# A change to a kernel

A Trainium2 kernel in raw Bass. Each change is traced through the code before it is run; then its result is given, and at the end why.

## The inputs

From the reference program:

~~~python
D_MODEL = 1024
BATCH = 1
SEQ = 1024
DEPTH = 1
GLA_HEADS = 4
GLA_DK = 128
GLA_DV = 256
GLA_KEY = GLA_HEADS * GLA_DK
GLA_VAL = GLA_HEADS * GLA_DV
GLA_GATE_RANK = 16
GLA_GATE_NORM = 16.0
GLA_CHUNK = 64
LRU_WIDTH = 1344
LRU_BLOCKS = 8
LRU_BW = LRU_WIDTH // LRU_BLOCKS
LRU_CONV = 4
LRU_C = 8.0
LRU_MIN_RAD = 0.9
LRU_MAX_RAD = 0.999
D_FF = 3 * D_MODEL
FFN_CONV = 3
EPS = 1e-6
D_PROJ = 2 * GLA_KEY + 2 * GLA_VAL + GLA_GATE_RANK + 2 * LRU_WIDTH + 2 * D_MODEL
kernel_name = "hybrid_gla_rglru_convffn"
_drawn_inputs = setup_inputs
def setup_inputs(seed: int = 0) -> dict:
    key = jax.random.key(seed)
    ks = jax.random.split(key, 24)
    L = DEPTH
    def nrm(k, shape, fan_in):
        return jax.random.normal(k, shape, jnp.float32) * (fan_in ** -0.5)
    def gain(k, shape):
        return 1.0 + 0.02 * jax.random.normal(k, shape, jnp.float32)
    def small(k, shape):
        return 0.01 * jax.random.normal(k, shape, jnp.float32)
    x = jax.random.normal(ks[0], (BATCH, SEQ, D_MODEL), jnp.float32)
    rad = jax.random.uniform(ks[13], (L, LRU_WIDTH), jnp.float32, LRU_MIN_RAD, LRU_MAX_RAD)
    lru_a_param = jnp.log(jnp.expm1(-jnp.log(rad)))
    return {
        "x": x,
        "attn_norm": gain(ks[1], (L, D_MODEL)),
        "w_in": nrm(ks[2], (L, D_MODEL, D_PROJ), D_MODEL),
        "gla_wf2": nrm(ks[3], (L, GLA_GATE_RANK, GLA_KEY), GLA_GATE_RANK),
        "gla_bf2": small(ks[4], (L, GLA_KEY)),
        "gla_onorm": gain(ks[5], (L, GLA_DV)),
        "gla_wo": nrm(ks[6], (L, GLA_VAL, D_MODEL), GLA_VAL),
        "lru_conv_w": nrm(ks[7], (L, LRU_CONV, LRU_WIDTH), LRU_CONV),
        "lru_conv_b": small(ks[8], (L, LRU_WIDTH)),
        "lru_wa": nrm(ks[9], (L, LRU_BLOCKS, LRU_BW, LRU_BW), LRU_BW),
        "lru_ba": small(ks[10], (L, LRU_WIDTH)),
        "lru_wx": nrm(ks[11], (L, LRU_BLOCKS, LRU_BW, LRU_BW), LRU_BW),
        "lru_bx": small(ks[12], (L, LRU_WIDTH)),
        "lru_a_param": lru_a_param,
        "lru_wo": nrm(ks[14], (L, LRU_WIDTH, D_MODEL), LRU_WIDTH),
        "w_out": nrm(ks[15], (L, D_MODEL, D_MODEL), D_MODEL),
        "ffn_norm": gain(ks[16], (L, D_MODEL)),
        "ffn_wup": nrm(ks[17], (L, D_MODEL, 2 * D_FF), D_MODEL),
        "ffn_conv_w": nrm(ks[18], (L, FFN_CONV, 2 * D_FF), FFN_CONV),
        "ffn_conv_b": small(ks[19], (L, 2 * D_FF)),
        "ffn_wdown": nrm(ks[20], (L, D_FF, D_MODEL), D_FF),
        "final_norm": gain(ks[21], (D_MODEL,)),
    }
def setup_inputs(seed=0):
    import zlib
    import numpy as np
    out = dict(_drawn_inputs(seed))
    spreads = {}
    factors = {'attn_norm': 3.349,
     'gla_bf2': 8.0,
     'gla_onorm': 7.852,
     'lru_conv_b': 6.166,
     'lru_ba': 64.0,
     'lru_bx': 64.0,
     'ffn_norm': 11.865,
     'ffn_conv_b': 23.237,
     'final_norm': 7.532}
    for name, (base, spread) in spreads.items():
        noise = np.random.default_rng([zlib.crc32(name.encode()), seed]).standard_normal(out[name].shape)
        drawn = base * np.exp(spread * noise) if base else spread * noise
        out[name] = __import__('jax').numpy.asarray(drawn.astype(out[name].dtype))
    for name, factor in factors.items():
        out[name] = (out[name] * factor).astype(out[name].dtype)
    return out
~~~

## The kernel

This version passes the check below. Parts that the changes do not touch are left out, as marked.

~~~python
from contextlib import ExitStack
import concourse.bass as bass
from concourse import mybir
F32 = mybir.dt.float32
F32R = mybir.dt.float32r
ALU = mybir.AluOpType
ACT = mybir.ActivationFunctionType
P = 128
D = 1024
S = 1024
KD = D // P
HALF = 512
EPS = 1e-6
HEADS, DK, DV, CHUNK = 4, 128, 256, 64
RANK = 16
PAIRS = S // P
GATE_NORM = 16.0
LW = 1344
BW = LW // 8
LT = 112
LTILES = LW // LT
LGROUPS = LTILES // 3
FF = 3 * D
FT = FF // P
C_Q = 0
C_K = C_Q + HEADS * DK
C_V = C_K + HEADS * DK
C_G = C_V + HEADS * DV
C_F = C_G + HEADS * DV
C_LX = C_F + RANK
C_LG = C_LX + LW
C_GA = C_LG + LW
C_GB = C_GA + D
U_F = 0
U_QKV0 = 1
U_HEAD = U_QKV0 + 4
U_G3 = U_HEAD + 6 * (HEADS - 1)
U_YA = U_G3 + 2
U_LRU = U_YA + 2 * KD
U_GB = U_LRU + 8 * LGROUPS
U_YB = U_GB + KD
U_OUT = U_YB + 2 * KD
U_UP = U_OUT + 2 * KD
U_DN = U_UP + 2 * FT
U_END = U_DN + 2 * FT
A_NORM, A_BF2, A_ONORM, A_FNORM, A_FB, A_W2 = 0, 8, 12, 14, 22, 70
N_A = A_W2 + 2 * FT
N_B = 4 * FT
L_W, L_B, L_BA, L_BX, L_AP = 0, 4 * LTILES, 5 * LTILES, 6 * LTILES, 7 * LTILES
N_L = 8 * LTILES
class Unit:
    def __init__(self, const, per=0, i=None, extra=(0, 0), apart=(0, 0)):
        self.const, self.per, self.i, self.extra, self.apart = const, per, i, extra, apart
    def __add__(self, n):
        return Unit(self.const + n, self.per, self.i, self.extra, self.apart)
    def value(self, const, per):
        return const if self.i is None else self.i * per + const
    def slot(self):
        return self.const % 2
    def done(self, n=1):
        return self.value(self.const + n, self.per)
    def loaded(self):
        return self.value(16 * (self.const // 2 + 1 + 3 * self.extra[0]), 8 * self.per + 48 * self.extra[1])
    def ps(self, n=0):
        return self.value(self.const // 2 + n - self.apart[0], self.per // 2 - self.apart[1])
def lru_unit(g, r):
    return Unit(U_LRU + r, 8, g, extra=(int(r >= 6), 1), apart=(int(r >= 8), 1))
def ffn_unit(j):
    apart = LGROUPS + 2 * KD
    return late_unit(U_UP + 2 * j, apart=apart) if isinstance(j, int) else late_unit(U_UP, 2, j, apart=apart)
def gb_uses(slot):
    return sum(1 for u in range(U_YB) if u % 2 == slot) - LGROUPS
def late_unit(const, per=0, i=None, apart=LGROUPS):
    return Unit(const, per, i, extra=(LGROUPS, 0), apart=(apart, 0))
class Order:
    def __init__(self, eng, sem):
        self.eng, self.sem, self.base, self.n = eng, sem, 0, 0
    def after(self, ins):
        ins.then_inc(self.sem, 1)
        self.n += 1
        self.eng.wait_ge(self.sem, self.base + self.n)
    def enter(self, i, per):
        self.saved = (self.base, self.n, per)
        self.base, self.n = i * per + (self.base + self.n), 0
    def leave(self, times):
        base, n, per = self.saved
        assert self.n == per, (self.n, per)
        self.base, self.n = base + n + per * times, 0
def build(nc, x, attn_norm, w_in, gla_wf2, gla_bf2, gla_onorm, gla_wo, lru_conv_w, lru_conv_b,
          lru_wa, lru_ba, lru_wx, lru_bx, lru_a_param, lru_wo, w_out, ffn_norm, ffn_wup,
          ffn_conv_w, ffn_conv_b, ffn_wdown, final_norm, out):
    ds = bass.ds
    ctx = ExitStack()
    with ctx:
        def sb(name, shape, dt=F32, scope=ctx):
            return scope.enter_context(nc.sbuf_tensor(name, shape, dt))
        def sem(name):
            return ctx.enter_context(nc.semaphore(name))
        vec_a = sb("vec_a", [P, N_A])
        vec_b = sb("vec_b", [P, N_B])
        vec_l = sb("vec_l", [LT, N_L])
        ident = sb("ident", [P, P])
        causal = sb("causal", [P, P])
        ones = sb("ones", [P, CHUNK])
        onorm_half = sb("onorm_half", [P, 2])
        sp2 = sb("sp2", [LT, LTILES])
        half_b = sb("half_b", [LT, 2 * LTILES])
        soft = sb("soft", [LT, 4, LTILES])
        sumsq = sb("sumsq", [P, 8])
        ms = sb("ms", [P, 8])
        rs = sb("rs", [P, 8])
        newton = sb("newton", [P, 8])
        wf_raw = sb("wf_raw", [RANK, HEADS * DK])
# ... lines 114 to 163 left out
        ya.close()
        lru = ExitStack()
        hl = sb("hl", [LT, LTILES, S], scope=lru)
        xc_hi = sb("xc_hi", [LT, 3, S], F32R, lru)
        xc_lo = sb("xc_lo", [LT, 3, S], F32R, lru)
        conv = sb("conv", [LT, S], scope=lru)
        la = sb("la", [LT, 3, S], scope=lru)
        lb = sb("lb", [LT, 3, S], scope=lru)
        lc = sb("lc", [LT, 3, S], scope=lru)
        lru.close()
        mg = ExitStack()
        hl_lo = sb("hl_lo", [LT, LTILES, S], F32R, mg)
        t_b = sb("t_b", [P, KD, S], scope=mg)
        m = sb("m", [P, KD, S], scope=mg)
# ... lines 178 to 206 left out
        pp = [ctx.enter_context(nc.psum_tensor(f"pp{i}", [P, 1024], F32)) for i in range(4)]
        at_ps, o_ps = pp[2][:, 0:P], pp[2][:, HALF:HALF + DV]
        tr_ps, ds_ps = pp[3][:, 0:P + DV], pp[3][:, HALF:2 * HALF]
        m_dram = nc.dram_tensor("m_scratch", [P, KD, S], F32, kind="Internal").ap()
        x2_dram = nc.dram_tensor("x2_scratch", [P, KD, S], F32, kind="Internal").ap()
        w_rounded = sem("w_rounded")
        w_split = sem("w_split")
        unit_done = sem("unit_done")
# ... lines 215 to 265 left out
        xc_split = sem("xc_split")
        ra_ready = sem("ra_ready")
        rx_ready = sem("rx_ready")
        ra_free = sem("ra_free")
        rx_free = sem("rx_free")
        lru_act = sem("lru_act")
        lru_out = sem("lru_out")
# ... lines 273 to 288 left out
        ps_free = [sem("ps_free0"), sem("ps_free1")]
# ... lines 290 to 292 left out
        def gla_q(t, p, c):
            return t[:, p * 256 + c * P:p * 256 + (c + 1) * P]
        def gla_q_tokens(t, p):
            return t[:, p * 256:p * 256 + 384].rearrange("a (c x) -> a c x", x=192)[:, :, 0:CHUNK]
        def q_chunks(t, c):
            return t[:, 0:PAIRS * 256].rearrange("a (p x) -> a p x", x=256)[
                :, :, c * 192:c * 192 + CHUNK]
        def chunks(t, c):
            return t[:, :].rearrange("a (p x) -> a p x", x=P)[:, :, c * CHUNK:(c + 1) * CHUNK]
        def f32(ap):
            return ap.bitcast(F32)
        def cols(src, c0, n):
            return src[0].rearrange("(k p) e -> p k e", p=P)[:, :, ds(c0, n)]
# ... lines 306 to 320 left out
            def load(u, src, rows=P, shape=None):
                if u.const >= 2:
                    sp.wait_ge(w_split, u.done(-1))
                    sp.sem_inc(slots_freed, 1)
                else:
                    sp.wait_ge(setup, 4)
                dst = w_raw[0:rows, u.slot(), :]
                if shape:
                    dst = dst[:, 0:shape[0] * shape[1]].rearrange("p (a b) -> p a b", b=shape[1])
                sp.dma_start(dst, src).then_inc(w_loaded[u.slot()], 16)
            def load_cols(u, w, c0, n=P):
                load(u, cols(w, c0, n), shape=(KD, n))
            load_cols(Unit(U_F), w_in, C_F)
            def load_qkv(u, h):
                load_cols(u, w_in, h * DK + C_Q)
                load_cols(u + 1, w_in, h * DK + C_K)
                load_cols(u + 2, w_in, h * DV + C_V)
                load_cols(u + 3, w_in, h * DV + (C_V + P))
            def load_g(u, h):
                load_cols(u, w_in, h * DV + C_G)
                load_cols(u + 1, w_in, h * DV + (C_G + P))
# ... lines 342 to 375 left out
            def load_rows(u0, w, nk):
                with sp.Fori(0, nk // 2) as kk:
                    for r in range(2):
                        load(Unit(u0 + r, 2, kk), w[0, ds(kk * (2 * P) + r * P, P), :])
# ... lines 380 to 426 left out
        def _(act):
            order = Order(act, act_order)
            fn = nc.scalar.activation
            def round_unit(u):
                act.wait_ge(w_loaded[u.slot()], u.loaded())
                if u.const >= 2:
                    act.wait_ge(unit_done, u.done(-1))
                fn(w_hi[:, u.slot(), :], w_raw[:, u.slot(), :], ACT.Copy).then_inc(w_rounded, 1)
            def rsqrt_seed(n0, n1, nth):
                act.wait_ge(ms_ready, nth)
                order.after(fn(rs[:, n0:n1], ms[:, n0:n1], ACT.Ln))
                fn(rs[:, n0:n1], rs[:, n0:n1], ACT.Exp, scale=-0.5).then_inc(rs0_ready, 1)
            def round_transposed(dst, xr, t, nth):
                act.wait_ge(xr_ready, nth)
                fn(dst[:, :, t * P:(t + 1) * P], xr[:, t % 2, :].rearrange("p (k c) -> p k c", c=P),
                   ACT.Copy).then_inc(xr_rounded, 1)
# ... lines 443 to 455 left out
            def gla_gate(u, h, d):
                act.wait_ge(unit_done, (u + d).done())
                fn(sg[:, d, :], pp[(u + d).slot()][:, :], ACT.Tanh, scale=0.5).then_inc(g_tanh, 1)
# ... lines 459 to 523 left out
            with act.Fori(0, KD) as c:
                u = Unit(U_YA, 2, c)
                round_unit(u + 1)
                act.wait_ge(unit_done, u.done())
                act.wait_ge(ps_free[(u + 1).slot()], (u + 1).ps())
                fn(t_a[:, :], pp[u.slot()][:, :], ACT.Tanh, scale=0.5).then_inc(ps_free[u.slot()], 1)
                round_unit(u + 2)
            act.wait_ge(m_stored, 16 * KD)
            with act.Fori(0, LGROUPS) as g:
                order.enter(g, 3)
                for r in range(6):
                    round_unit(lru_unit(g, r + 1))
                    if r >= 3:
                        u = lru_unit(g, r)
                        act.wait_ge(unit_done, u.done())
                        fn(hl[:, ds(g * 3 + (r - 3), 1), :].rearrange("p a s -> p (a s)"),
                           pp[u.slot()][0:LT, :], ACT.Gelu_apprx_tanh).then_inc(ps_free[u.slot()], 1)
                round_unit(lru_unit(g, 7))
                act.wait_ge(xc_split, g * 3 + 1)
                for o in range(3):
                    if o == 2:
                        round_unit_after_gates = lru_unit(g, 8)
                    act.wait_ge(ra_ready, g * 3 + (o + 1))
                    fn(la[:, o, :], pp[2][0:LT, :], ACT.Tanh, scale=0.5,
                       bias=half_b[:, ds(g * 3 + o, 1)]).then_inc(ra_free, 1)
                    act.wait_ge(rx_ready, g * 3 + (o + 1))
                    fn(lc[:, o, :], pp[3][0:LT, :], ACT.Tanh, scale=0.5,
                       bias=half_b[:, ds(g * 3 + (o + LTILES), 1)]).then_inc(rx_free, 1)
                    if o == 2:
                        round_unit(round_unit_after_gates)
                    act.wait_ge(ra_free, g * 3 + (o + 1))
                    order.after(fn(la[:, o, :], la[:, o, :], ACT.Tanh, scale=sp2[:, ds(g * 3 + o, 1)],
                                   bias=sp2[:, ds(g * 3 + o, 1)]))
                    fn(lb[:, o, :], la[:, o, :], ACT.Sqrt).then_inc(lru_act, 1)
            order.leave(LGROUPS)
            act.wait_ge(lru_out, LTILES)
            with act.Fori(0, KD // 2) as c:
                for r in range(2):
                    u = late_unit(U_GB + r, 2, c)
                    round_unit(u + 1)
                    act.wait_ge(unit_done, u.done())
                    fn(t_b[:, ds(c * 2 + r, 1), :].rearrange("p a s -> p (a s)"), pp[u.slot()][:, :],
                       ACT.Tanh, scale=0.5).then_inc(ps_free[u.slot()], 1)
            act.wait_ge(unit_done, U_YB)
            for k in range(LTILES):
                fn(hl_hi[:, k, :], hl[:, k, :], ACT.Copy).then_inc(hl_rounded, 1)
                if k == 3:
                    round_unit(late_unit(U_YB + 1))
            for r in range(1, 4):
                round_unit(late_unit(U_YB + r + 1))
            with act.Fori(1, KD // 2) as c:
                for r in range(4):
                    round_unit(late_unit(U_YB + r + 1, 4, c))
            def contract(raw, a_hi, nk, u0, scale, ready, nth, last):
                for half in range(2):
                    def step(kk, r, more=True):
                        k = kk * 2 + r
                        u = late_unit(u0 + half * nk + r, 2, kk) if not isinstance(kk, int) else \
                            late_unit(u0 + half * nk + 2 * kk + r)
                        if half == 0:
                            act.wait_ge(ready, k + 1)
                        act.wait_ge(unit_done, u.done(-1))
                        fn(a_hi[:, u.slot(), :], raw[:, ds(k, 1), half * HALF:(half + 1) * HALF].rearrange(
                            "p a s -> p (a s)"), ACT.Copy, scale=scale).then_inc(a_rounded, 1)
                        if more:
                            round_unit(u + 1)
# ... lines 590 to 632 left out
        def _(dve):
# ... lines 634 to 637 left out
            def split_unit(u):
                dve.wait_ge(w_rounded, u.done())
                tt(w_lo[:, u.slot(), :], w_raw[:, u.slot(), :], f32(w_hi[:, u.slot(), :]),
                   ALU.subtract).then_inc(w_split, 1)
            def rsqrt(n0, n1, width, sums, nth):
                dve.wait_ge(*sums)
                ts(ms[:, n0:n1], sumsq[:, n0:n1], 1.0 / width, EPS, ALU.mult, ALU.add).then_inc(ms_ready, 1)
                dve.wait_ge(ms_ready, nth)
                dve.wait_ge(rs0_ready, nth)
                after(tt(newton[:, n0:n1], rs[:, n0:n1], rs[:, n0:n1], ALU.mult))
                after(tt(newton[:, n0:n1], newton[:, n0:n1], ms[:, n0:n1], ALU.mult))
                after(ts(newton[:, n0:n1], newton[:, n0:n1], -0.5, 1.5, ALU.mult, ALU.add))
                after(tt(rs[:, n0:n1], rs[:, n0:n1], newton[:, n0:n1], ALU.mult))
            def norm_transposed(src, xn, xr, gain0, dst_hi, dst_lo, base):
                gain = vec_a[:, gain0:gain0 + KD].unsqueeze(2).broadcast_to([P, KD, P])
                def scale(t):
                    if t >= 2:
                        dve.wait_ge(xT_ready, base + t - 1)
                    ts(xn[:, t % 2, :], src[:, t, :], rs[:, t:t + 1], None, ALU.mult).then_inc(xn_ready, 1)
                scale(0)
                scale(1)
                for t in range(KD):
                    dve.wait_ge(xT_ready, base + t + 1)
                    tt(xr[:, t % 2, :].rearrange("p (k c) -> p k c", c=P),
                       pp[t % 4][:, :].rearrange("p (k c) -> p k c", c=P), gain, ALU.mult).then_inc(xr_ready, 1)
                    if t + 2 < KD:
                        scale(t + 2)
                    dve.wait_ge(xr_ready, base + t + 1)
                    dve.wait_ge(xr_rounded, base + t + 1)
                    tt(dst_lo[:, :, t * P:(t + 1) * P], xr[:, t % 2, :].rearrange("p (k c) -> p k c", c=P),
                       f32(dst_hi[:, :, t * P:(t + 1) * P]), ALU.subtract).then_inc(xT_split, 1)
                dve.wait_ge(xT_split, base + KD)
            dve.wait_ge(vecs_T, 3)
            copy(vec_a[:, :], pp[0][:, 0:N_A]).then_inc(vecs, 1)
            copy(vec_b[:, :], pp[1][:, 0:N_B]).then_inc(vecs, 1)
            copy(vec_l[:, :], pp[2][0:LT, 0:N_L]).then_inc(vecs, 1)
            dve.wait_ge(vecs, 3)
            ts(onorm_half[:, :], vec_a[:, A_ONORM:A_FNORM], 0.5, None, ALU.mult)
# ... lines 676 to 683 left out
            for n in (13, 11, 9, 7, 5, 3, 1):
                after(tt(poly, poly, z, ALU.mult))
                after(ts(poly, poly, 1.0 / n, None, ALU.add))
            after(tt(poly, poly, s, ALU.mult))
            after(ts(z, vec_l[:, L_AP:N_L], 0.0, 2.0, ALU.max, ALU.mult))
            after(stt(sp2[:, :], poly, 4.0, z, ALU.mult, ALU.add))
            rsqrt(0, 4, D, (squared, 4), 1)
            rsqrt(4, 8, D, (squared, 8), 2)
            norm_transposed(x_in, xn1, xr1, A_NORM, h_hi, h_lo, 0)
            split_unit(Unit(U_F))
            for t in (q_hi, q_lo):
                nc.vector.memset(f32(t[:, :]), 0.0)
            for t in (kt_hi, kt_lo):
                nc.vector.memset(f32(t[:, :, :]), 0.0)
            split_unit(Unit(U_QKV0))
            dve.wait_ge(rows_loaded, 16 * 13)
            dve.wait_ge(unit_done, 1)
            after(copy(f_hi[:, :], pp[0][0:RANK, :]))
            tt(f_lo[:, :], pp[0][0:RANK, :], f32(f_hi[:, :]), ALU.subtract).then_inc(ps_free[0], 1)
            def forget_weights(h):
                part = wf_raw[:, ds(h * DK, DK)]
                after(copy(wf_hi[:, :], part))
                tt(wf_lo[:, :], part, f32(wf_hi[:, :]), ALU.subtract).then_inc(wf_ready, 1)
            def gla_qkv(u, h, final):
                bias = vec_a[:, ds(h + A_BF2, 1)]
                dve.wait_ge(z_abs, h + 1)
                ts(cum[:, :], pp[2][:, :], bias, 0.0, ALU.add, ALU.min).then_inc(z_free, 1)
                dve.wait_ge(z_free, h + 1)
                dve.wait_ge(sp_ready, h + 1)
# ... lines 713 to 719 left out
                tt(ks[:, :].rearrange("p (n c) -> p n c", c=CHUNK),
                   by_chunk[:, :, CHUNK - 1:CHUNK].broadcast_to([P, S // CHUNK, CHUNK]), by_chunk,
                   ALU.subtract).then_inc(bdiff_ready, 1)
                split_unit(u + 1)
                if final:
# ... lines 725 to 727 left out
                dve.wait_ge(gates_ready, h * 3 + 1)
                dve.wait_ge(unit_done, u.done())
                stt(g1[:, :], pp[u.slot()][:, :], DK ** -0.5, g1[:, :], ALU.mult, ALU.mult).then_inc(ps_free[u.slot()], 1)
                dve.wait_ge(qk_rounded, h * 2 + 1)
# ... lines 732 to 745 left out
            def gla_final(h):
                for d, ps in ((0, pp[3]), (1, pp[2])):
                    dve.wait_ge(oT_ready, h * 2 + (d + 1))
                    stt(og_raw[:, ds(h * 2 + d, 1), :].rearrange("p a s -> p (a s)"), ps[:, :],
                        onorm_half[:, d:d + 1], sg[:, d, :], ALU.mult, ALU.mult).then_inc(og_ready, 1)
            def gla_gate(u, h, d):
                dve.wait_ge(g_tanh, h * 2 + (d + 1))
                stt(sg[:, d, :], sg[:, d, :], 1.0, pp[(u + d).slot()][:, :], ALU.add,
                    ALU.mult).then_inc(ps_free[(u + d).slot()], 1)
            def gla_steps(u, h, more=True):
# ... lines 756 to 759 left out
                for p in range(PAIRS):
# ... lines 761 to 778 left out
                    for c in range(2):
                        slot = 1 - c
                        stt(s_raw[:, :], s_raw[:, :], decay[:, 2 * p + c:2 * p + c + 1],
                            ds_ps[:, c * DV:(c + 1) * DV], ALU.mult, ALU.add).then_inc(s_updated, 1)
                        dve.wait_ge(s_updated, n * 2 + (c + 1))
                        dve.wait_ge(s_rounded, n * 2 + (c + 1))
                        tt(s_lo[:, slot, :], s_raw[:, :], f32(s_hi[:, slot, :]), ALU.subtract).then_inc(s_split, 1)
                gla_gate(u, h, 1)
            nc.vector.memset(at_raw[:, :], 0.0)
# ... lines 788 to 800 left out
            for k in range(KD):
                dve.wait_ge(og_rounded, k + 1)
                tt(og_lo[:, k, :], og_raw[:, k, :], f32(og_hi[:, k, :]), ALU.subtract).then_inc(og_split, 1)
            with dve.Fori(0, KD) as c:
                u = Unit(U_YA, 2, c)
                wo = u + 1
                split_unit(u + 1)
                split_unit(u + 2)
                dve.wait_ge(ps_free[u.slot()], u.ps(1))
                dve.wait_ge(unit_done, wo.done())
                stt(m_a[:, ds(c, 1), :].rearrange("p a s -> p (a s)"), t_a[:, :], 1.0,
                    pp[wo.slot()][:, :], ALU.add, ALU.mult).then_inc(ps_free[wo.slot()], 1)
            dve.wait_ge(m_stored, 16 * KD)
            with dve.Fori(0, LGROUPS) as g:
                order.enter(g, 3 * 4 + 3 * 8)
                for r in range(7):
                    split_unit(lru_unit(g, r + 1))
                    if r < 3:
                        u = lru_unit(g, r)
                        ps = pp[u.slot()]
                        def col(at):
                            return vec_l[:, ds(g * 3 + (at + r), 1)]
                        dve.wait_ge(unit_done, u.done())
                        if r:
                            dve.wait_ge(xc_split, g * 3 + r)
                        after(ts(conv[:, :], ps[0:LT, :], col(L_W + 3 * LTILES), col(L_B), ALU.mult, ALU.add))
                        after(stt(conv[:, 1:], ps[0:LT, :S - 1], col(L_W + 2 * LTILES), conv[:, 1:], ALU.mult, ALU.add))
                        after(stt(conv[:, 2:], ps[0:LT, :S - 2], col(L_W + LTILES), conv[:, 2:], ALU.mult, ALU.add))
                        stt(conv[:, 3:], ps[0:LT, :S - 3], col(L_W), conv[:, 3:], ALU.mult,
                            ALU.add).then_inc(ps_free[u.slot()], 1)
                        dve.wait_ge(ps_free[u.slot()], u.ps(1))
                        after(copy(xc_hi[:, r, :], conv[:, :]))
                        tt(xc_lo[:, r, :], conv[:, :], f32(xc_hi[:, r, :]), ALU.subtract).then_inc(xc_split, 1)
                for o in range(3):
                    A, B, C = la[:, o, :], lb[:, o, :], lc[:, o, :]
                    gate = lru_unit(g, 3 + o)
                    dve.wait_ge(lru_act, g * 3 + (o + 1))
                    after(ts(A, A, 1.0, None, ALU.add))
                    after(nc.vector.reciprocal(A, A))
                    after(stt(B, C, 1.0, B, ALU.add, ALU.mult))
                    after(tt(B, B, A, ALU.mult))
                    after(tt(C, f32(xc_hi[:, o, :]), f32(xc_lo[:, o, :]), ALU.add))
                    after(tt(B, B, C, ALU.mult))
                    after(ts(A, A, 2.0, -1.0, ALU.mult, ALU.add))
                    after(nc.vector.tensor_tensor_scan(C, A, B, 0.0, ALU.mult, ALU.add))
                    dve.wait_ge(ps_free[gate.slot()], gate.ps(1))
                    out_tile = hl[:, ds(g * 3 + o, 1), :].rearrange("p a s -> p (a s)")
                    tt(out_tile, out_tile, C, ALU.mult).then_inc(lru_out, 1)
                    if o == 0:
                        split_unit(lru_unit(g, 8))
            order.leave(LGROUPS)
            for n in range(KD):
                split_unit(late_unit(U_GB + n + 1))
            for k in range(LTILES):
                dve.wait_ge(hl_rounded, k + 1)
                tt(hl_lo[:, k, :], hl[:, k, :], f32(hl_hi[:, k, :]), ALU.subtract).then_inc(hl_split, 1)
                if k == 3:
                    split_unit(late_unit(U_YB + 1))
            def branch_b(i, n, u):
                c = i * 2 + n
                dve.wait_ge(unit_done, u.done())
                stt(yb[:, :], t_b[:, ds(c, 1), :].rearrange("p a s -> p (a s)"), 1.0, pp[2 + n][:, :],
                    ALU.add, ALU.mult).then_inc(yb_free[n], 1)
                dve.wait_ge(yb_free[n], i + 1)
                merged = m[:, ds(c, 1), :].rearrange("p a s -> p (a s)")
                tt(merged, merged, yb[:, :], ALU.add).then_inc(m_ready, 1)
                dve.wait_ge(m_ready, c + 1)
            dve.wait_ge(m_loaded, 16)
# ... lines 869 to 873 left out
            with dve.Fori(1, KD // 2) as c:
                u = late_unit(U_YB, 4, c)
                for n in range(2):
                    split_unit(u + (2 * n + 1))
                    split_unit(u + (2 * n + 2))
                    branch_b(c, n, u + (2 * n + 1))
            def contract(raw, a_hi, a_lo, nk, u0, scale, nth, last, residual, stored):
                for half in range(2):
                    def split_act(kk, r):
                        k = kk * 2 + r
                        slot = (u0 + r) % 2
                        dve.wait_ge(a_rounded, k + (nth + half * nk + 1))
                        stt(a_lo[:, slot, :], raw[:, ds(k, 1), half * HALF:(half + 1) * HALF].rearrange(
                            "p a s -> p (a s)"), scale, f32(a_hi[:, slot, :]), ALU.mult,
                            ALU.subtract).then_inc(a_split, 1)
                    def unit(kk, r):
                        return late_unit(u0 + half * nk + 2 * kk + r) if isinstance(kk, int) else \
                            late_unit(u0 + half * nk + r, 2, kk)
                    def store(t0):
                        for t in range(4):
                            dve.wait_ge(unit_done, u0 + (t0 // 4 + 1) * nk)
                            tt(residual[:, t0 + t, :], pp[t][:, :], residual[:, t0 + t, :],
                               ALU.add).then_inc(acc_stored, 1)
# ... lines 897 to 943 left out
        def _(pe):
            mm = nc.tensor.matmul
            def split_product(dst, s_hi_, s_lo_, m_hi_, m_lo_, start, stop):
                mm(dst, s_hi_, m_hi_, start=start, stop=False)
                mm(dst, s_hi_, m_lo_, start=False, stop=False)
                return mm(dst, s_lo_, m_hi_, start=False, stop=stop)
            def weights(u, k, n=P, rows=P):
                return (w_hi[0:rows, u.slot(), k * n:(k + 1) * n], w_lo[0:rows, u.slot(), k * n:(k + 1) * n])
            def begin(u):
                pe.wait_ge(w_split, u.done())
                if not (u.i is None and u.ps() == 0):
                    pe.wait_ge(ps_free[u.slot()], u.ps())
            def project(u, a_hi, a_lo, n=P, parts=range(8), wait_k=None):
                if 0 in parts:
                    begin(u)
                for part in parts:
                    half, k0 = part // 4, 2 * (part % 4)
                    for k in (k0, k0 + 1):
                        if wait_k and half == 0:
                            pe.wait_ge(wait_k, k + 1)
                        tok = slice(half * HALF, (half + 1) * HALF)
                        last = split_product(pp[u.slot()][0:n, tok], *weights(u, k, n), a_hi[:, k, tok],
                                             a_lo[:, k, tok], k == 0, k == KD - 1)
                if 7 in parts:
                    last.then_inc(unit_done, 1)
            def transpose_tiles(xn, base, free):
                for t in range(KD):
                    pe.wait_ge(xn_ready, base + t + 1)
                    if t >= 4:
                        pe.wait_ge(xr_ready, base + t - 3)
                    elif free:
                        pe.wait_ge(*free)
                    for k in range(KD):
                        last = nc.tensor.transpose(pp[t % 4][:, k * P:(k + 1) * P],
                                                   xn[:, t % 2, k * P:(k + 1) * P], ident[:, :])
                    last.then_inc(xT_ready, 1)
# ... lines 980 to 1004 left out
            def gla_final(h):
                pe.wait_ge(on_ready, h + 1)
                pe.wait_ge(s_updated, (h + 1) * (2 * PAIRS))
                for d, ps in ((0, pp[3]), (1, pp[2])):
                    for p in range(PAIRS):
                        last = nc.tensor.transpose(ps[:, p * P:(p + 1) * P], vo[:, p, d * P:(d + 1) * P], ident[:, :])
                    last.then_inc(oT_ready, 1)
            def gla_steps(u, h):
# ... lines 1013 to 1018 left out
                for p in range(PAIRS):
# ... lines 1020 to 1028 left out
                    split_product(at_ps, k_hi[:, tok], k_lo[:, tok], gla_q_tokens(q_hi, p), gla_q_tokens(q_lo, p),
                                  True, True).then_inc(at_ready, 1)
                    g = u + p // 4
                    project(g, h_hi, h_lo, parts=[2 * (p % 4)])
# ... lines 1033 to 1035 left out
                    for c in range(2):
                        last = split_product(ds_ps[:, c * DV:(c + 1) * DV], kt_hi[:, c, :], kt_lo[:, c, :],
                                             v_hi[:, :], v_lo[:, :], True, True)
                    last.then_inc(ds_ready, 1)
                    project(g, h_hi, h_lo, parts=[2 * (p % 4) + 1])
                    if p:
# ... lines 1042 to 1050 left out
                    split_product(o_ps, gla_q(q_hi, p, 1), gla_q(q_lo, p, 1), s_hi[:, 1, :], s_lo[:, 1, :],
                                  False, True).then_inc(o_ready, 1)
            gla_qkv(Unit(U_QKV0), 0, False)
            with pe.Fori(0, HEADS - 1) as h:
# ... lines 1055 to 1060 left out
                project(u, h_hi, h_lo)
                project(u + 1, og_hi, og_lo, wait_k=og_split)
            with pe.Fori(0, LGROUPS) as g:
                for r in range(6):
                    project(lru_unit(g, r), h_hi, h_lo, n=LT)
                wa, wx = lru_unit(g, 6), lru_unit(g, 7)
                pe.wait_ge(w_split, wx.done())
                pe.wait_ge(xc_split, g * 3 + 3)
                for o in range(3):
                    tiles = range(max(0, o - 1), min(2, o + 1) + 1)
                    for u, ps, ready, free in ((wa, pp[2], ra_ready, ra_free), (wx, pp[3], rx_ready, rx_free)):
                        if o:
                            pe.wait_ge(free, g * 3 + o)
                        for half in range(2):
                            tok = slice(half * HALF, (half + 1) * HALF)
                            for k in tiles:
                                c0 = k * 3 * LT + o * LT
                                last = split_product(
                                    ps[0:LT, tok], w_hi[0:LT, u.slot(), c0:c0 + LT], w_lo[0:LT, u.slot(), c0:c0 + LT],
                                    xc_hi[:, k, tok], xc_lo[:, k, tok], k == tiles[0], k == tiles[-1])
                        last.then_inc(ready, 1)
                pe.wait_ge(ra_ready, g * 3 + 3)
                pe.sem_inc(unit_done, 1)
                pe.wait_ge(rx_ready, g * 3 + 3)
                pe.sem_inc(unit_done, 1)
            with pe.Fori(0, KD // 2) as c:
                for r in range(2):
                    project(late_unit(U_GB + r, 2, c), h_hi, h_lo)
            pe.wait_ge(rx_free, LTILES)
            with pe.Fori(0, KD // 2) as c:
                for n in range(2):
                    for r in range(2):
                        u = late_unit(U_YB + 2 * n + r, 4, c)
                        pe.wait_ge(w_split, u.done())
                        for k in range(6):
                            pe.wait_ge(hl_split, 6 * r + k + 1)
                            for half in range(2):
                                tok = slice(half * HALF, (half + 1) * HALF)
                                last = split_product(pp[2 + n][:, tok], *weights(u, k, P, LT), hl_hi[:, 6 * r + k, tok],
                                                     hl_lo[:, 6 * r + k, tok], r + k == 0, r == 1 and k == 5)
                        last.then_inc(unit_done, 1)
            def contract(a_hi, a_lo, nk, u0, nth, free):
                for half in range(2):
                    def step(kk, r, first=False, final=False):
                        u = late_unit(u0 + half * nk + 2 * kk + r) if isinstance(kk, int) else \
                            late_unit(u0 + half * nk + r, 2, kk)
                        pe.wait_ge(w_split, u.done())
                        pe.wait_ge(a_split, kk * 2 + (nth + half * nk + r + 1))
                        for t in range(4):
# ... lines 1110 to 1115 left out
                            for c in range(2):
                                col = slice(c * HALF, (c + 1) * HALF)
                                last = split_product(
                                    pp[t][:, col], a_hi[:, u.slot(), tok], a_lo[:, u.slot(), tok],
                                    w_hi[:, u.slot(), col], w_lo[:, u.slot(), col], first, final)
                        last.then_inc(unit_done, 1)
                    step(0, 0, first=True)
                    step(0, 1)
# ... lines 1124 to 1138 left out
_INS = ["x", "attn_norm", "w_in", "gla_wf2", "gla_bf2", "gla_onorm", "gla_wo", "lru_conv_w", "lru_conv_b",
        "lru_wa", "lru_ba", "lru_wx", "lru_bx", "lru_a_param", "lru_wo", "w_out", "ffn_norm", "ffn_wup",
        "ffn_conv_w", "ffn_conv_b", "ffn_wdown", "final_norm"]
def kernel(**inputs):
# ... lines 1143 to 1148 left out
    for name in _INS:
        a = _np.ascontiguousarray(inputs[name])
        arrays[f"in_{name}_dram"] = a
        args.append(nc.dram_tensor(f"in_{name}_dram", a.shape, _mybir.dt.from_np(a.dtype), kind="ExternalInput").ap())
    out = nc.dram_tensor("out_dram", (1, S, D), _mybir.dt.float32, kind="ExternalOutput").ap()
# ... lines 1154 to 1157 left out
~~~

## The check

Each version is built for the chip and then run in the instruction-level simulator with its race detector on. The run must end, and the outputs must be finite and agree with the reference within bounds. A version can fail by a data race, a semaphore race, a deadlock, NaN or inf, wrong values, a read of memory that it has not written, or a refusal by the build. The simulator fills memory that was never written with NaN and refuses most reads of bytes that still belong to an earlier tile. The race detector takes semaphore waits and drains, with what follows from them, as order. Queue order serves between TensorE's matmuls and transposes, except in the row-tile case below; on another engine it does not order a compute instruction's write after an earlier compute instruction's read, whatever the distance. It also counts as data races, when nothing orders them, two engines on one PSUM bank and 32-partition quadrant, reads included; two matmuls from different row tiles of one tiling mode into one bank and quadrant; and two Pool instructions in which different Q7 cores both read or both write the same 16 partitions, the cores being counted from each operand's start partition. A wait on an engine's compute instruction covers its earlier compute instructions. Most reads of SBUF or PSUM bytes last written under another tensor's name are refused, padding included.

## Change 1, to the kernel above

~~~diff
--- before.py
+++ after.py
@@ -104,6 +104,7 @@
         ones = sb("ones", [P, CHUNK])
         onorm_half = sb("onorm_half", [P, 2])
         sp2 = sb("sp2", [LT, LTILES])
+        minus_sp4 = sb("minus_sp4", [LT, LTILES])
         half_b = sb("half_b", [LT, 2 * LTILES])
         soft = sb("soft", [LT, 4, LTILES])
         sumsq = sb("sumsq", [P, 8])
@@ -167,8 +168,9 @@
         xc_hi = sb("xc_hi", [LT, 3, S], F32R, lru)
         xc_lo = sb("xc_lo", [LT, 3, S], F32R, lru)
         conv = sb("conv", [LT, S], scope=lru)
+        lb = sb("lb", [LT, S], scope=lru)
+        lw = sb("lw", [LT, S], scope=lru)
         la = sb("la", [LT, 3, S], scope=lru)
-        lb = sb("lb", [LT, 3, S], scope=lru)
         lc = sb("lc", [LT, 3, S], scope=lru)
         lru.close()
         mg = ExitStack()
@@ -529,8 +531,14 @@
                 fn(t_a[:, :], pp[u.slot()][:, :], ACT.Tanh, scale=0.5).then_inc(ps_free[u.slot()], 1)
                 round_unit(u + 2)
             act.wait_ge(m_stored, 16 * KD)
-            with act.Fori(0, LGROUPS) as g:
-                order.enter(g, 3)
+            def decay_terms(g, o, first=False):
+                if not first:
+                    act.wait_ge(lru_out, g * 3 + o)
+                scale, minus = sp2[:, ds(g * 3 + o, 1)], minus_sp4[:, ds(g * 3 + o, 1)]
+                order.after(fn(lw[:, :], la[:, o, :], ACT.Exp, scale=minus, bias=minus))
+                order.after(fn(la[:, o, :], la[:, o, :], ACT.Tanh, scale=scale, bias=scale))
+                fn(lb[:, :], la[:, o, :], ACT.Sqrt).then_inc(lru_act, 1)
+            def lru_group(g, before):
                 for r in range(6):
                     round_unit(lru_unit(g, r + 1))
                     if r >= 3:
@@ -538,32 +546,45 @@
                         act.wait_ge(unit_done, u.done())
                         fn(hl[:, ds(g * 3 + (r - 3), 1), :].rearrange("p a s -> p (a s)"),
                            pp[u.slot()][0:LT, :], ACT.Gelu_apprx_tanh).then_inc(ps_free[u.slot()], 1)
+                    if r in (0, 2, 4):
+                        before(r // 2)
                 round_unit(lru_unit(g, 7))
-                act.wait_ge(xc_split, g * 3 + 1)
                 for o in range(3):
+                    u = lru_unit(g, 6)
                     if o == 2:
-                        round_unit_after_gates = lru_unit(g, 8)
-                    act.wait_ge(ra_ready, g * 3 + (o + 1))
+                        act.wait_ge(unit_done, u.done())
+                    else:
+                        act.wait_ge(ra_ready, g * 2 + (o + 1))
                     fn(la[:, o, :], pp[2][0:LT, :], ACT.Tanh, scale=0.5,
                        bias=half_b[:, ds(g * 3 + o, 1)]).then_inc(ra_free, 1)
+                    if o == 2:
+                        round_unit(lru_unit(g, 8))
                     act.wait_ge(rx_ready, g * 3 + (o + 1))
                     fn(lc[:, o, :], pp[3][0:LT, :], ACT.Tanh, scale=0.5,
                        bias=half_b[:, ds(g * 3 + (o + LTILES), 1)]).then_inc(rx_free, 1)
-                    if o == 2:
-                        round_unit(round_unit_after_gates)
-                    act.wait_ge(ra_free, g * 3 + (o + 1))
-                    order.after(fn(la[:, o, :], la[:, o, :], ACT.Tanh, scale=sp2[:, ds(g * 3 + o, 1)],
-                                   bias=sp2[:, ds(g * 3 + o, 1)]))
-                    fn(lb[:, o, :], la[:, o, :], ACT.Sqrt).then_inc(lru_act, 1)
-            order.leave(LGROUPS)
+            lru_group(0, lambda o: None)
+            decay_terms(0, 0, first=True)
+            with act.Fori(1, LGROUPS) as g:
+                order.enter(g - 1, 3 * 2)
+                lru_group(g, lambda o: decay_terms(g - 1, o) if o else None)
+                decay_terms(g, 0)
+            order.leave(LGROUPS - 1)
+            def merge_gate(u, c):
+                act.wait_ge(unit_done, u.done())
+                fn(t_b[:, ds(c, 1), :].rearrange("p a s -> p (a s)"), pp[u.slot()][:, :],
+                   ACT.Tanh, scale=0.5).then_inc(ps_free[u.slot()], 1)
+            for c in range(2):
+                round_unit(late_unit(U_GB + c + 1))
+                decay_terms(LGROUPS - 1, c + 1)
+                if c == 0:
+                    merge_gate(late_unit(U_GB), 0)
             act.wait_ge(lru_out, LTILES)
-            with act.Fori(0, KD // 2) as c:
+            merge_gate(late_unit(U_GB + 1), 1)
+            with act.Fori(1, KD // 2) as c:
                 for r in range(2):
                     u = late_unit(U_GB + r, 2, c)
                     round_unit(u + 1)
-                    act.wait_ge(unit_done, u.done())
-                    fn(t_b[:, ds(c * 2 + r, 1), :].rearrange("p a s -> p (a s)"), pp[u.slot()][:, :],
-                       ACT.Tanh, scale=0.5).then_inc(ps_free[u.slot()], 1)
+                    merge_gate(u, c * 2 + r)
             act.wait_ge(unit_done, U_YB)
             for k in range(LTILES):
                 fn(hl_hi[:, k, :], hl[:, k, :], ACT.Copy).then_inc(hl_rounded, 1)
@@ -687,6 +708,7 @@
             after(tt(poly, poly, s, ALU.mult))
             after(ts(z, vec_l[:, L_AP:N_L], 0.0, 2.0, ALU.max, ALU.mult))
             after(stt(sp2[:, :], poly, 4.0, z, ALU.mult, ALU.add))
+            ts(minus_sp4[:, :], sp2[:, :], -2.0, None, ALU.mult)
             rsqrt(0, 4, D, (squared, 4), 1)
             rsqrt(4, 8, D, (squared, 8), 2)
             norm_transposed(x_in, xn1, xr1, A_NORM, h_hi, h_lo, 0)
@@ -811,45 +833,69 @@
                 stt(m_a[:, ds(c, 1), :].rearrange("p a s -> p (a s)"), t_a[:, :], 1.0,
                     pp[wo.slot()][:, :], ALU.add, ALU.mult).then_inc(ps_free[wo.slot()], 1)
             dve.wait_ge(m_stored, 16 * KD)
-            with dve.Fori(0, LGROUPS) as g:
-                order.enter(g, 3 * 4 + 3 * 8)
-                for r in range(7):
-                    split_unit(lru_unit(g, r + 1))
-                    if r < 3:
-                        u = lru_unit(g, r)
-                        ps = pp[u.slot()]
-                        def col(at):
-                            return vec_l[:, ds(g * 3 + (at + r), 1)]
-                        dve.wait_ge(unit_done, u.done())
-                        if r:
-                            dve.wait_ge(xc_split, g * 3 + r)
-                        after(ts(conv[:, :], ps[0:LT, :], col(L_W + 3 * LTILES), col(L_B), ALU.mult, ALU.add))
-                        after(stt(conv[:, 1:], ps[0:LT, :S - 1], col(L_W + 2 * LTILES), conv[:, 1:], ALU.mult, ALU.add))
-                        after(stt(conv[:, 2:], ps[0:LT, :S - 2], col(L_W + LTILES), conv[:, 2:], ALU.mult, ALU.add))
-                        stt(conv[:, 3:], ps[0:LT, :S - 3], col(L_W), conv[:, 3:], ALU.mult,
-                            ALU.add).then_inc(ps_free[u.slot()], 1)
-                        dve.wait_ge(ps_free[u.slot()], u.ps(1))
-                        after(copy(xc_hi[:, r, :], conv[:, :]))
-                        tt(xc_lo[:, r, :], conv[:, :], f32(xc_hi[:, r, :]), ALU.subtract).then_inc(xc_split, 1)
-                for o in range(3):
-                    A, B, C = la[:, o, :], lb[:, o, :], lc[:, o, :]
-                    gate = lru_unit(g, 3 + o)
-                    dve.wait_ge(lru_act, g * 3 + (o + 1))
-                    after(ts(A, A, 1.0, None, ALU.add))
-                    after(nc.vector.reciprocal(A, A))
-                    after(stt(B, C, 1.0, B, ALU.add, ALU.mult))
-                    after(tt(B, B, A, ALU.mult))
-                    after(tt(C, f32(xc_hi[:, o, :]), f32(xc_lo[:, o, :]), ALU.add))
-                    after(tt(B, B, C, ALU.mult))
-                    after(ts(A, A, 2.0, -1.0, ALU.mult, ALU.add))
-                    after(nc.vector.tensor_tensor_scan(C, A, B, 0.0, ALU.mult, ALU.add))
-                    dve.wait_ge(ps_free[gate.slot()], gate.ps(1))
-                    out_tile = hl[:, ds(g * 3 + o, 1), :].rearrange("p a s -> p (a s)")
-                    tt(out_tile, out_tile, C, ALU.mult).then_inc(lru_out, 1)
-                    if o == 0:
-                        split_unit(lru_unit(g, 8))
-            order.leave(LGROUPS)
-            for n in range(KD):
+            def convolve(g, r):
+                u = lru_unit(g, r)
+                ps = pp[u.slot()]
+                def col(at):
+                    return vec_l[:, ds(g * 3 + (at + r), 1)]
+                dve.wait_ge(unit_done, u.done())
+                if r:
+                    dve.wait_ge(xc_split, g * 3 + r)
+                after(ts(conv[:, :], ps[0:LT, :], col(L_W + 3 * LTILES), col(L_B), ALU.mult, ALU.add))
+                after(stt(conv[:, 1:], ps[0:LT, :S - 1], col(L_W + 2 * LTILES), conv[:, 1:], ALU.mult, ALU.add))
+                after(stt(conv[:, 2:], ps[0:LT, :S - 2], col(L_W + LTILES), conv[:, 2:], ALU.mult, ALU.add))
+                stt(conv[:, 3:], ps[0:LT, :S - 3], col(L_W), conv[:, 3:], ALU.mult,
+                    ALU.add).then_inc(ps_free[u.slot()], 1)
+                dve.wait_ge(ps_free[u.slot()], u.ps(1))
+                after(copy(xc_hi[:, r, :], conv[:, :]))
+                tt(xc_lo[:, r, :], conv[:, :], f32(xc_hi[:, r, :]), ALU.subtract).then_inc(xc_split, 1)
+            def gated_input(g, o):
+                C = lc[:, o, :]
+                dve.wait_ge(rx_free, g * 3 + (o + 1))
+                after(tt(conv[:, :], f32(xc_hi[:, o, :]), f32(xc_lo[:, o, :]), ALU.add))
+                after(stt(C, C, 1.0, conv[:, :], ALU.add, ALU.mult))
+            def recur(g, o):
+                A, B, C, W = la[:, o, :], lb[:, :], lc[:, o, :], lw[:, :]
+                gate = lru_unit(g, 3 + o)
+                dve.wait_ge(lru_act, g * 3 + (o + 1))
+                after(ts(W, W, 1.0, None, ALU.add))
+                after(stt(A, A, 1.0, W, ALU.add, ALU.mult))
+                after(ts(A, A, -0.5, 2.0, ALU.mult, ALU.add))
+                after(tt(W, W, A, ALU.mult))
+                after(tt(B, B, W, ALU.mult))
+                after(stt(B, B, 0.5, C, ALU.mult, ALU.mult))
+                after(ts(W, W, -1.0, None, ALU.add))
+                after(nc.vector.tensor_tensor_scan(C, W, B, 0.0, ALU.mult, ALU.add))
+                dve.wait_ge(ps_free[gate.slot()], gate.ps(1))
+                out_tile = hl[:, ds(g * 3 + o, 1), :].rearrange("p a s -> p (a s)")
+                tt(out_tile, out_tile, C, ALU.mult).then_inc(lru_out, 1)
+            def lru_group(g, before):
+                split_unit(lru_unit(g, 1))
+                before(0)
+                split_unit(lru_unit(g, 2))
+                convolve(g, 0)
+                split_unit(lru_unit(g, 3))
+                convolve(g, 1)
+                before(1)
+                split_unit(lru_unit(g, 4))
+                convolve(g, 2)
+                split_unit(lru_unit(g, 5))
+                before(2)
+                split_unit(lru_unit(g, 6))
+                split_unit(lru_unit(g, 7))
+                gated_input(g, 0)
+                gated_input(g, 1)
+                split_unit(lru_unit(g, 8))
+                gated_input(g, 2)
+            lru_group(0, lambda o: None)
+            with dve.Fori(1, LGROUPS) as g:
+                order.enter(g - 1, 3 * 4 + 3 * 2 + 3 * 8)
+                lru_group(g, lambda o: recur(g - 1, o))
+            order.leave(LGROUPS - 1)
+            for o in range(3):
+                split_unit(late_unit(U_GB + o + 1))
+                recur(LGROUPS - 1, o)
+            for n in range(3, KD):
                 split_unit(late_unit(U_GB + n + 1))
             for k in range(LTILES):
                 dve.wait_ge(hl_rounded, k + 1)
@@ -1064,13 +1110,14 @@
                 for r in range(6):
                     project(lru_unit(g, r), h_hi, h_lo, n=LT)
                 wa, wx = lru_unit(g, 6), lru_unit(g, 7)
-                pe.wait_ge(w_split, wx.done())
                 pe.wait_ge(xc_split, g * 3 + 3)
                 for o in range(3):
                     tiles = range(max(0, o - 1), min(2, o + 1) + 1)
                     for u, ps, ready, free in ((wa, pp[2], ra_ready, ra_free), (wx, pp[3], rx_ready, rx_free)):
                         if o:
                             pe.wait_ge(free, g * 3 + o)
+                        else:
+                            pe.wait_ge(w_split, u.done())
                         for half in range(2):
                             tok = slice(half * HALF, (half + 1) * HALF)
                             for k in tiles:
@@ -1078,9 +1125,10 @@
                                 last = split_product(
                                     ps[0:LT, tok], w_hi[0:LT, u.slot(), c0:c0 + LT], w_lo[0:LT, u.slot(), c0:c0 + LT],
                                     xc_hi[:, k, tok], xc_lo[:, k, tok], k == tiles[0], k == tiles[-1])
-                        last.then_inc(ready, 1)
-                pe.wait_ge(ra_ready, g * 3 + 3)
-                pe.sem_inc(unit_done, 1)
+                        if u is wa and o == 2:
+                            last.then_inc(unit_done, 1)
+                        else:
+                            last.then_inc(ready, 1)
                 pe.wait_ge(rx_ready, g * 3 + 3)
                 pe.sem_inc(unit_done, 1)
             with pe.Fori(0, KD // 2) as c:
~~~

### Trace

1. The diff, in order.
 - SBUF: adds `minus_sp4` [112,12]. `lb` shrinks to one tile, `lw` is new, and `la` moves after them.
 - ACT group loop: `decay_terms` (Exp into `lw`, Tanh on `la`, Sqrt into `lb`) is split off and, for tiles 1 and 2, deferred by a group. `act.wait_ge(ra_free, ...)` and the `xc_split` wait go. The third `wa` gate waits on `unit_done`, and `ra_ready` counts 2 per group.
 - ACT tail: two U_GB units are interleaved with the last decay terms.
 - DVE setup: writes `minus_sp4`.
 - DVE groups: `convolve`, `gated_input`, `recur` and `lru_group`, with `recur` one group late, then a tail loop.
 - PE: `w_split` is waited per weight, and the last `wa` matmul increments `unit_done`.

2. Constants. LTILES = 12 and LGROUPS = 4. U_HEAD = 5, U_G3 = 23, U_YA = 25, U_LRU = 41, U_GB = 73, U_YB = 81. Unit n is rounded or split when its semaphore reaches n+1.

3. Space. The lru scope after `xc_lo` held conv 4 + la 12 + lb 12 + lc 12 = 40 KiB. It now holds 4 + 4 + 4 + 12 + 12 = 36 KiB. `minus_sp4` adds 48 bytes a partition. The growth is small.

4. `minus_sp4` is written by `ts(minus_sp4, sp2, -2.0)` after the awaited `stt(sp2...)`. ACT reads it much later, past waits on later DVE increments such as `ms_ready`, which cover it. Rows 0..111 are written and read.

5. Algebra. With y = sp2·(la+1) and T = tanh(y), the old decay was a = 2/(1+T) − 1 = exp(−2y). The new `lw` is exp(−2y) and W = 1 + a. A = (T+1)·W is near 2, and −0.5·A + 2 is a Newton factor, so W becomes 2/(1+T). B = sqrt(T)·W·0.5·C with C = (C+1)·x equals the old product, and W − 1 is the decay. The Newton step also removes most of the Exp table's error, which the Trainium skill's ScalarE page measures at up to 165 ULP. The values agree.

6. Does `decay_terms` read `la` unordered, now that the `ra_free` wait is gone? The skill's VectorE page reports stale same-engine reads on ScalarE too without a semaphore. For `la[:,0]`, ACT waited `unit_done` of unit 6 at o=2. PE reached that after `wait_ge(free, g*3+2)` on `ra_free`, so the tile 0 write is covered. Tile 1 waits `lru_out` ≥ 3g+1. DVE incremented it after `gated_input(g,2)` waited `rx_free` ≥ 3g+3, which covers all three `la` writes. Tile 2 closes by the same chain.

7. Reuse of `lw` and `lb`: each `decay_terms` after the first waits `lru_out` ≥ 3g+o, past the previous `recur`. In-place Tanh follows Exp through `order.after`, and DVE writes A after `lru_act`, which covers Sqrt's read.

8. Reuse of `la[:,2]` and `lc[:,2]` in group g: `recur(g-1,2)` must finish first. ACT's gates wait on PE, and PE waits `w_split` of unit 6, which DVE issues after `before(2)`. That orders it.

9. `conv` in `gated_input(g,0)`: the last reader is the `xc_lo` subtraction of `convolve(g,2)`. `rx_free` ≥ 3g+1 follows PE's `xc_split` ≥ 3g+3. PSUM pp[2] in the next group, where PE waits no `ra_free` at o=0: its `xc_split` wait follows DVE's `rx_free` ≥ 3g wait, which covers the earlier ACT reads.

10. Order counts. ACT makes 2 `order.after` calls per `decay_terms`, three times a trip, matching 3*2. DVE makes 12 in `convolve`, 6 in `gated_input` and 8 × 3 in `recur`, which is 42 and matches the argument. `enter(g-1, ...)` starts at 0 and `leave(LGROUPS - 1)` covers 3 trips.

11. Progress inside a middle trip, g=1.
 - DVE splits unit 1 and runs `recur(0,0)`, fed by `decay_terms(0,0)`.
 - ACT at r=2 rounds unit 3, then waits `lru_out` ≥ 1, already reachable. DVE needs `lru_act` ≥ 2 only after split 3 and `convolve(1,1)`, so that is met.
 - ACT at r=4 needs unit 4 done. PE needs split 4 and `convolve(1,2)`'s release of slot 1, both before DVE's `before(2)`.
 
 The loop advances.

12. PE handoff: the third `wa` matmul raises `unit_done` to 48+8g. ACT waits exactly `lru_unit(g,6).done()` = 48+8g, then rounds unit 8, whose condition `done(-1)` is also 48+8g. `ra_ready` gets 2 increments a group and ACT waits 2g+1 and 2g+2. This agrees.

13. The tail, with numbers. On leaving group 3, ACT has rounded unit 73 (`lru_unit(3,8)`), so `w_rounded` = 74. ACT then runs `for c in range(2)`:
 - c=0: `round_unit(late_unit(U_GB + 1))`, unit 74, `w_rounded` = 75; `decay_terms(3,1)` waits `lru_out` ≥ 10; then `merge_gate`.
 - c=1: unit 75, `w_rounded` = 76; `decay_terms(3,2)` waits `lru_out` ≥ 11 and raises `lru_act` to 12.
 - Then `act.wait_ge(lru_out, LTILES)`, that is ≥ 12.

 Unit 76 is rounded only in the following `Fori(1, KD // 2)`: c=1, r=0, `round_unit(u + 1)` with u = 75.

14. DVE's tail is `split_unit(late_unit(U_GB + o + 1))` then `recur(LGROUPS - 1, o)`:
 - o=0: split 74 waits `w_rounded` ≥ 75, met; `recur(3,0)` gives `lru_out` = 10.
 - o=1: split 75 waits ≥ 76, met; `recur(3,1)` gives 11.
 - o=2: split 76 waits `w_rounded` ≥ 77, while `recur(3,2)`, the twelfth `lru_out`, stands behind it.

15. Can anything else release either side? `w_rounded` is raised once per `round_unit`, on ACT alone, and ACT sits at `lru_out` ≥ 12. `lru_out` is raised only at the end of `recur`, on DVE, which sits at `w_rounded` ≥ 77. Each engine's waits run in its program order, so neither can skip ahead. The old code had every `recur` before any split past unit 73, so no such cycle existed. This is a closed cycle on every schedule.

16. `merge_gate(..., 0)` writing `t_b[:,0]` while `recur(3,1)` and `recur(3,2)` are pending: if it lies over `xc_hi`, that tile's last DVE reads precede `lru_out` = 10, and ACT waited for it. No race is seen.

17. Weighing. Data ordering, counts and algebra hold where printed. The tail cycle between ACT's wait for `lru_out` 12 and DVE's wait for `w_rounded` 77 is certain and independent of timing. The forecast is a deadlock after the last LRU group, with `recur(3,2)` never started.

Verdict before the run: it deadlocks (chance of passing: 3 in 100).

### Result

The version deadlocked.

~~~text
DeadlockException: Deadlock detected!
simulate(): machine quiescent with 14 timeline(s) still parked — deadlock:
  Core 0: DVE waits for ACT, ACT waits for DVE.
  The program has branches, so an instruction said to be still to come may never run.
  Core 0: DVE is stuck at I-3107 (TensorTensor, kernel.py:661): w_rounded (Sem100) is 76 and must be >= 77. ACT I-1427 (Activation, kernel.py:436) would add 1, but comes 7 instructions after I-1410, where ACT is stuck; 22 more instructions would add to it.
  Core 0: ACT is stuck at I-1410 (EventSemaphore, just before
~~~

## Trying a fix

Steps 13 to 15 found this fault. DVE stands at `w_rounded` 76, needing 77, the split of unit 76 ahead of `recur(3,2)`; ACT at I-1410 is its wait for `lru_out` 12, though the message is cut there. The repair moves that split behind the last `recur`.

~~~diff
--- before.py
+++ after.py
@@ -894,7 +894,8 @@
             order.leave(LGROUPS - 1)
             for o in range(3):
-                split_unit(late_unit(U_GB + o + 1))
+                if o < 2:
+                    split_unit(late_unit(U_GB + o + 1))
                 recur(LGROUPS - 1, o)
-            for n in range(3, KD):
+            for n in range(2, KD):
                 split_unit(late_unit(U_GB + n + 1))
             for k in range(LTILES):
~~~

DVE now reaches `recur(3,2)` with `lru_act` at 12 and raises `lru_out` to 12. ACT then runs the gate of unit 74, whose weights are already split, and rounds unit 76 for the moved split. Units 74 to 81 are still split once each, and no space or order count changes. The remaining risk is a race hidden by the deadlock, likely in left-out lines that load `m` over the old scope; it seems small. Chance of passing: 88 in 100.

The patched version passed the check.

The pass confirms that this tail cycle is gone and that nothing it hid trips the check; the patched version was not run on a chip. The patch cures the fault. It gives up only the split of unit 76 ahead of `recur(3,2)`. Rounding unit 76 on ACT before the `lru_out` wait is another place to mend, not run. The forecast's remark on loading `m` was a guess at left-out lines.

## Why change 1 failed

The deciding rule comes from the code: each engine stops at its own wait, and only the other engine's later instruction could release it. Before the change, the inline recurrence of every tile came before any split past unit 73, which protected these lines. A chip would hang too, since the Trainium skill's page on debugging hangs lists unsatisfiable semaphore waits as a cause (not run).

The trace in hindsight. Steps 13 and 14 decided it, and step 15 closed the cycle; their counts recompute.

The patched version, which keeps every other changed line, also settles for the checker the closed doubts on `la`, `lw`, `lb`, `conv`, the `order` counts of 6 and 42, and the `unit_done` handoff at 48+8g. Step 16 rested on a condition about where `t_b` lies. The patched version has that same write and no race was reported. Step 5's accuracy claim is borne out only as far as the check's bounds.

To carry over. When work is deferred past a loop and interleaved with load, round or split units on two engines, count in the tail how many units each engine handles before its next cross-engine wait. The consumer must not ask for a unit that the producer issues only after a wait on the consumer's own later result.
